# A change to a kernel

A Trainium2 kernel in raw Bass. Each change is traced through the code before it is run; then its result is given, and at the end why.

## The inputs

From the reference program:

~~~python
D_MODEL = 1024
BATCH = 1
SEQ = 256
DEPTH = 2
N_MIXERS = 2
N_EVEN = (DEPTH + 1) // 2
N_ODD = DEPTH // 2
NORM_EPS = 1e-6
RWKV_HEAD_DIM = 64
RWKV_HEADS = D_MODEL // RWKV_HEAD_DIM
LORA_DECAY = 64
LORA_AAA = 64
LORA_MV = 32
LORA_GATE = 160
LNX_EPS = 64e-5
N_SHIFT_MIX = 6
S5_GROUP = 16
S5_GROUPS = D_MODEL // S5_GROUP
S5_STATE = 64
S5_DT_MIN = 1e-3
S5_DT_MAX = 1e-1
S5_EIG_MAX = -1e-4
D_FF = 2816
N_EXPERTS = 8
TOP_K = 2
D_EXPERT = 3584
MOE_BLOCK = 256
kernel_name = 'rwkv7_s5_moe_hybrid'
~~~

The reference program's inputs, by name, type and shape:

~~~text
x: float32 [1, 256, 1024]
norm_mix: float32 [2, 1024]
norm_ffn: float32 [2, 1024]
final_norm: float32 [1024]
rwkv_mu: float32 [1, 6, 1024]
rwkv_w_rkv: float32 [1, 3, 1024, 1024]
rwkv_w0: float32 [1, 1024]
rwkv_w1: float32 [1, 1024, 64]
rwkv_w2: float32 [1, 64, 1024]
rwkv_a0: float32 [1, 1024]
rwkv_a1: float32 [1, 1024, 64]
rwkv_a2: float32 [1, 64, 1024]
rwkv_g1: float32 [1, 1024, 160]
rwkv_g2: float32 [1, 160, 1024]
rwkv_k_k: float32 [1, 1024]
rwkv_k_a: float32 [1, 1024]
rwkv_r_k: float32 [1, 16, 64]
rwkv_lnx_w: float32 [1, 1024]
rwkv_lnx_b: float32 [1, 1024]
rwkv_w_o: float32 [1, 1024, 1024]
rwkv_v0: float32 [0, 1024]
rwkv_v1: float32 [0, 1024, 32]
rwkv_v2: float32 [0, 32, 1024]
s5_lam_re: float32 [1, 64, 64]
s5_lam_im: float32 [1, 64, 64]
s5_log_step: float32 [1, 64]
s5_b_re: float32 [1, 64, 64, 16]
s5_b_im: float32 [1, 64, 64, 16]
s5_c_re: float32 [1, 64, 16, 64]
s5_c_im: float32 [1, 64, 16, 64]
s5_d: float32 [1, 1024]
s5_w_glu: float32 [1, 1024, 2048]
s5_b_glu: float32 [1, 2048]
ffn_gate: float32 [1, 1024, 2816]
ffn_up: float32 [1, 1024, 2816]
ffn_down: float32 [1, 2816, 1024]
moe_router: float32 [1, 1024, 8]
moe_gate: float32 [1, 8, 1024, 3584]
moe_up: float32 [1, 8, 1024, 3584]
moe_down: float32 [1, 8, 3584, 1024]
~~~

## The kernel

This version passes the check below. Parts that the changes do not touch are left out, as marked.

~~~python
from contextlib import ExitStack
import math
import numpy as np
import concourse.bass as bass
from concourse import mybir
F32 = mybir.dt.float32
F32R = mybir.dt.float32r
I32 = mybir.dt.int32
U32 = mybir.dt.uint32
ALU = mybir.AluOpType
ACT = mybir.ActivationFunctionType
AX_X = mybir.AxisListType.X
P = 128
D = 1024
T = 256
KC = D // P
HEADS, HD = 16, 64
FF, FE, NEXP = 2816, 3584, 8
STATES = 64
CH = 64
# ... lines 21 to 24 left out
NSQ = 16
NFFN = FF // P
NGLU = 8
T_FFN, T_GLU = NSQ, NSQ + NFFN
FM = FE // P
WIDE, NARROW = 3 * D, 2 * D
# ... lines 31 to 36 left out
C_TOK = C_IOTA + 128
C_E8 = C_TOK + 256
C_RST = C_E8 + 8
C_MAG = C_RST + 512
C_END = C_MAG + 8
# ... lines 42 to 61 left out
def build(nc, xT, prm_d, con_d, wsq, wffn, wglu, wmoe, lora1_d, lora2_d, s5p_d, s5b_d, s5c_d, rout_d, out_d):
    with ExitStack() as ctx:
        base = 16512
        usable = 229368
        def at(name, shape, dt, off_kb=None, off=None):
            o = base + (int(off_kb * 1024) if off is None else off)
            n = int(np.prod(shape[1:])) * 4
            assert o + n <= usable, (name, o, n)
            return nc.alloc_sbuf_tensor_at(name, shape, dt, offset=o)
        def sem(name):
            return ctx.enter_context(nc.semaphore(name))
        RAW = at("RAW", [P, 2, WIDE], F32, 0)
        WHI = at("WHI", [P, 2, WIDE], F32R, 24)
        WLO = at("WLO", [P, 2, WIDE], F32R, 48)
        HT = at("HT", [P, KC, T], F32, 72)
        CON = at("CON", [P, C_END], F32, 80)
# ... lines 78 to 150 left out
        RAWM = at("RAWM", [P, 2, WIDE], F32, r(0))
        XTH = at("XTH", [P, 2, D], F32R, r(24))
        XTL = at("XTL", [P, 2, D], F32R, r(32))
        XGH = at("XGH", [P, KC, P], F32R, r(40))
        XGL = at("XGL", [P, KC, P], F32R, r(44))
        MSG = at("MSG", [P, 2, P], F32, r(48))
        MHF = at("MHF", [P, 2, P], F32, r(49))
        MHH = at("MHH", [P, 2, P], F32R, r(50))
        MHL = at("MHL", [P, 2, P], F32R, r(51))
        OH = at("OH", [P, D], F32R, r(52))
        OL = at("OL", [P, D], F32R, r(56))
        SEL = at("SEL", [P, 2, P], F32R, r(60))
        SELT = at("SELT", [P, T], F32R, r(61))
        ROUT = at("ROUT", [P, KC, 8], F32, r(63))
        RT = at("RT", [P, 2, 16, 16], F32, r(64))
        POS = at("POS", [P, 2, 16], F32, r(66))
# ... lines 167 to 173 stand in the diff
        ident, ones = CON[:, C_ID:C_ID + P], CON[:, C_ONE:C_ONE + P]
        head_ones = CON[:, C_HEAD:C_HEAD + P]
# ... lines 176 to 185 left out
        def S(name):
            if name not in names:
                names[name] = sem(name)
            return names[name]
# ... lines 190 to 192 left out
            def link(ins):
                count[0] += 1
                ins.then_inc(S(name), 1)
                eng.wait_ge(S(name), start + count[0])
# ... lines 197 to 199 left out
        def _(sp):
            def load(slot, src):
                sp.dma_start(RAW[:, slot, 0:src.shape[1]], src).then_inc(S(f"w_in{slot}"), 16)
            sp.dma_start(HT[:, :, :], xT).then_inc(S("x_in"), 16)
            sp.dma_start(PRM[:, :], prm_d).then_inc(S("const_in"), 16)
            sp.dma_start(CON[:, :], con_d).then_inc(S("const_in"), 16)
            load(0, wsq[0])
            load(1, wsq[1])
            sp.dma_start(LORA1[:, :, :], lora1_d).then_inc(S("lora_in"), 16)
# ... lines 209 to 230 stand in the diff
                sp.dma_start(dst, src).then_inc(S(f"m_in{r_}"), 16)
            sp.wait_ge(S("s_prod"), 1 + 64)
            sp.wait_ge(S("s_lin"), 1 + 32)
            moe_load(0, wmoe[0])
# ... lines 235 to 271 stand in the diff
                act.activation(NT[:, :], NT[:, :], ACT.Sqrt).then_inc(S("n_std"), 1)
            act.sem_inc(S("a_used"), 2)
            act.sem_inc(S("b_used"), 2)
            act.sem_inc(S("sq_out"), 2)
            act.sem_inc(S("y_out"), 1)
# ... lines 277 to 280 left out
            def split_x(m):
                act.wait_ge(S("mixed"), 8 * (m + 1))
                if m == 2:
                    act.wait_ge(S("a_used"), 2 + 4)
                act.activation(flat(XH[:, m % 2]), flat(XT[:, :, :]), ACT.Copy).then_inc(S("x_hi"), 1)
            def project_out(m, dest):
                with act.Fori(0, 2) as i:
                    for u in range(2):
                        act.wait_ge(S("a_used"), 2 + 4 * m + 2 * i + u + 1)
# ... lines 290 to 300 left out
            act.activation(TL[64:128, :], PS[64:128, 2, 0:T], ACT.Copy).then_inc(S("lora_act"), 1)
# ... lines 302 to 311 left out
            act.wait_ge(S("kk"), 1)
# ... lines 313 to 318 stand in the diff
                act.activation(flat(WI[:, :, :]), flat(CS[:, :, :]), ACT.Exp, scale=DECAY).then_inc(S("expd"), 1)
                act.wait_ge(S("ex"), i + 1)
                act.activation(flat(WX[:, :, :]), flat(WX[:, :, :]), ACT.Exp, scale=-DECAY).then_inc(S("expd"), 1)
                for u in range(2):
                    act.wait_ge(S("t_ps"), 2 * i + u + 1)
                    for b in range(2):
                        act.activation(VB[:, u, b, :, :], PS[:, 4 * u + b, 0:384].rearrange("p (a b) -> p a b", a=3),
                                       ACT.Copy).then_inc(S("t_sb"), 1)
                for l in range(1, LEVELS):
                    for u in range(2):
                        act.wait_ge(S("y_ps"), 12 * i + 2 * l + u + 1)
                        act.activation(flat(YS[:, u]), PS[:, 4 * u + 2, :], ACT.Copy).then_inc(S("y_sb"), 1)
# ... lines 331 to 345 left out
            act.activation(flat(FH[:, :, :]), flat(T1[:, :, :]), ACT.Copy).then_inc(S("f_hi"), 1)
# ... lines 347 to 356 left out
            act.wait_ge(S("h_out"), 4)
# ... lines 358 to 372 stand in the diff
            early_hi_a(T_FFN + 1, 1, T_FFN // 2)
# ... lines 374 to 377 left out
            for u in range(2):
# ... lines 379 to 384 stand in the diff
            for n in range(2):
# ... lines 386 to 392 left out
            with act.Fori(0, KC) as i:
                act.wait_ge(S("yq_ps"), 1 + 4 * i)
                for n, (src, scale) in enumerate(((BBT[:, 0, bass.ds(i, 1), :], 1.0), (BBT[:, 1, bass.ds(i, 1), :], 1.0),
                                                  (CRE[:, bass.ds(i * P, P)], 1.0), (CRE[:, bass.ds(i * P, P)], -1.0),
                                                  (CIM[:, bass.ds(i * P, P)], -1.0))):
                    if n < 2:
                        src = src.rearrange("p a b -> p (a b)")
                    act.activation(STG[:, n, :], src, ACT.Copy, scale=scale).then_inc(S("stg"), 1)
                act.activation(USTG[:, :], HN[:, bass.ds(i, 1), :].rearrange("p a b -> p (a b)"), ACT.Copy)\
                   .then_inc(S("stg"), 1)
            act.wait_ge(S("s_y"), 1 + KC)
# ... lines 404 to 409 stand in the diff
                act.wait_ge(S("a_used"), 2 + T_GLU + 2 * i + u + 1)
# ... lines 411 to 416 left out
            for u in range(2):
# ... lines 418 to 423 stand in the diff
            act.wait_ge(S("top"), 1)
            act.activation(RT[:, :, 7, 0:1], RT[:, :, 6, 0:1], ACT.Exp).then_inc(S("gate_exp"), 1)
# ... lines 426 to 468 stand in the diff
        def _(pe):
            def three(out, w, col, xh, xl, k_count=KC, first=True, last=True):
                mm = None
                for k in range(k_count):
                    wh = WHI[:, w, col + k * P:col + (k + 1) * P]
                    wl = WLO[:, w, col + k * P:col + (k + 1) * P]
                    for n, (a, b) in enumerate(((wh, xh(k)), (wh, xl(k)), (wl, xh(k)))):
                        mm = pe.matmul(out, a, b, start=first and k == 0 and n == 0,
                                       stop=last and k == k_count - 1 and n == 2)
                return mm
# ... lines 479 to 483 left out
            pe.sem_inc(S("yq_ps"), 1)
            pe.wait_ge(S("const_in"), 32)
# ... lines 486 to 492 stand in the diff
                    mm.then_inc(S("a_used"), 1)
# ... lines 494 to 520 left out
            def head_sums(src, bank, done):
                for j in range(KC):
                    mm = pe.matmul(half(bank + j // 2, j % 2), head_ones, src[:, j, :], start=True, stop=True)
                mm.then_inc(S(done), 1)
# ... lines 525 to 530 stand in the diff
# ... lines 531 to 569 left out
                for c in range(4):
                    b, po = c // 2, c % 2 * CH
                    tok, cols = slice(po, po + CH), slice(po, po + CH)
# ... lines 573 to 628 left out
# ... lines 629 to 644 stand in the diff
                    mm = three(half(u, h), u, h * D, lambda k: FH[:, k, :], lambda k: FL[:, k, :])
                mm.then_inc(S("a_used"), 1)
            def ffn_down(t, u, first):
                pe.wait_ge(S("b_lo"), t + 1)
# ... lines 649 to 659 left out
            with pe.Fori(1, NFFN // 2) as i:
                for u in range(2):
                    ffn_gate_up(i, u, True)
# ... lines 663 to 668 stand in the diff
# ... lines 669 to 672 left out
            with pe.Fori(0, KC) as i:
# ... lines 674 to 684 left out
                def read_out(q):
                    rows, cols = slice(32 * q, 32 * q + 32), slice(32 * q, 32 * q + 32)
# ... lines 687 to 698 left out
# ... lines 699 to 707 stand in the diff
                    mm = three(half(u, h), u, h * D, lambda k: FH[:, k, :], lambda k: FL[:, k, :])
                mm.then_inc(S("a_used"), 1)
# ... lines 710 to 712 left out
            with pe.Fori(1, NGLU // 2) as i:
# ... lines 714 to 719 stand in the diff
# ... lines 720 to 736 left out
# ... lines 737 to 748 stand in the diff
                for n in range(2):
                    for m, (x, w) in enumerate(((MHH, WHI), (MHH, WLO), (MHL, WHI))):
# ... lines 751 to 815 stand in the diff
            def norm(n, gain, dest):
                dve.wait_ge(S("n_sum"), n + 1)
                ts(NT[:, :], half(7, 0), 1.0 / D, NORM_EPS, ALU.mult, ALU.add).then_inc(S("n_var"), 1)
# ... lines 819 to 823 left out
            for name in ("s_g", "s_lin", "s_y", "h_moe", "o_lo"):
                dve.sem_inc(S(name), 1)
# ... lines 826 to 828 left out
            tt(XX[:, :, :], HNP[:, :, 0:T], HNP[:, :, 1:T + 1], ALU.subtract).then_inc(S("xx"), 1)
# ... lines 830 to 854 left out
            ts(flat(T2[:, :, :]), banks4, 1e-24, None, ALU.max).then_inc(S("kk"), 1)
# ... lines 856 to 859 left out
# ... lines 860 to 865 stand in the diff
                dve.tensor_tensor_scan(flat(CS[:, :, :]), CON[:, C_RST:C_RST + 512], flat(SG[:, pair, :]), 0.0,
                                       ALU.mult, ALU.add).then_inc(S("cs"), 1)
                dve.wait_ge(S("cs"), i + 1)
                tt(flat(WX[:, :, :]), flat(CS[:, :, :]), flat(SG[:, pair, :]), ALU.subtract).then_inc(S("ex"), 1)
# ... lines 870 to 977 left out
            link(tt(q(15), q(15), q(14), ALU.subtract))
# ... lines 979 to 992 stand in the diff
            early_lo_a(T_FFN + 1, 1)
            lo_b(0, 0, RAW[:, 0, :])
# ... lines 995 to 997 left out
            for u in range(2):
                ffn_step(NFFN // 2 - 1, u, False)
# ... lines 1000 to 1005 stand in the diff
            link(tt(tiles(PT1), tiles(BRE), coef(9), ALU.mult))
            link(tt(tiles(PT2), tiles(BIM), coef(15), ALU.mult))
            tt(BBR[:, :], PT1[:, :], PT2[:, :], ALU.subtract).then_inc(S("bb"), 1)
# ... lines 1009 to 1015 left out
            with dve.Fori(0, KC) as i:
                def table(x, q_):
                    return x[:, bass.ds(4 * i + q_, 1), :].to_broadcast([P, 2, T])
                for q_ in range(4):
# ... lines 1020 to 1028 left out
                    tt(SA[:, v, 1, :], SA[:, v, 1, :], SB_[:, v, 0, :], ALU.subtract).then_inc(S("s_rot"), 1)
# ... lines 1030 to 1035 left out
                hn = HN[:, bass.ds(i, 1), :].rearrange("p a b -> p (a b)")
# ... lines 1037 to 1042 stand in the diff
                stt(FHF[:, u, :], half(u, 0), prm("glu_a", t), FSG[:, u, :], ALU.add, ALU.mult).then_inc(S("g_mul"), 1)
                if ahead:
# ... lines 1045 to 1053 left out
            for u in range(2):
# ... lines 1055 to 1060 stand in the diff
            dve.wait_ge(S("logits"), 2)
            iota8 = CON[:, C_E8:C_E8 + 8]
# ... lines 1063 to 1072 left out
            dve.memset(GCOL[:, :, :], 0.0).then_inc(S("mask"), 1)
            dve.wait_ge(S("mask"), 1)
            dve.memset(GCOL[:, :, :], 0.0).then_inc(S("top"), 1)
# ... lines 1076 to 1085 left out
            for b in range(2):
# ... lines 1087 to 1089 left out
                link(ts(POS[:, b, 8:16], POS[:, b, 0:8], -float(P), None, ALU.add))
            v = lambda n, w=8: OV[0:1, n, 0:w]
# ... lines 1092 to 1150 stand in the diff
        def _(pool):
# ... lines 1152 to 1157 left out
            pool.sem_inc(S("s_prod"), 1)
            pool.wait_ge(S("xx"), 1)
            mix(XL0, 3, 1)
# ... lines 1161 to 1166 stand in the diff
            pool.wait_ge(S("p_zero"), 2)
            with pool.Fori(0, 4) as i:
                pair = bass.ds(2 * i, 2)
                pool.wait_ge(S("y_out"), 1 + 2 * i)
                pool.wait_ge(S("expd"), 3 * i + 2)
                tt(flat(BT[:, :, :]), flat(AG[:, pair, :]), flat(WI[:, :, :]), ALU.mult).then_inc(S("hat_p"), 1)
                tt(flat(KT[:, :, :]), flat(KQ[:, pair, :]), flat(WI[:, :, :]), ALU.mult).then_inc(S("hat_p"), 1)
                pool.tensor_copy(flat(VS[:, :, :]), flat(VV[:, pair, :])).then_inc(S("hat_p"), 1)
# ... lines 1175 to 1191 left out
            pool.wait_ge(S("f_lo"), 1)
# ... lines 1193 to 1198 stand in the diff
            magic = CON[:, C_MAG:C_MAG + 1].unsqueeze(2).to_broadcast([P, 4, T])
            quarter = CON[:, C_MAG + 1:C_MAG + 2].unsqueeze(2).to_broadcast([P, 4, T])
            step = chain(pool, "table_chain")
            for i in range(8):
# ... lines 1203 to 1210 left out
                tt(COS[:, four, :], TA, TB, ALU.subtract).then_inc(S("table"), 1)
                pool.wait_ge(S("table"), i + 1)
# ... lines 1213 to 1218 stand in the diff
                    v = q % 2
                    pool.wait_ge(S("s_g"), 1 + 8 * i + 2 * q + 2)
                    pool.wait_ge(S("yq_ps"), 1 + 4 * i if q < 2 else 4 * i + q)
                    pool.wait_ge(S("trig"), 2)
# ... lines 1223 to 1228 stand in the diff
    g = {k: np.asarray(v) for k, v in inputs.items()}
    col = lambda v: v.reshape(KC, P).T
# ... lines 1231 to 1234 left out
    def columns(w):
# ... lines 1236 to 1241 stand in the diff
    lora2 = np.zeros((P, 3, D), np.float32)
# ... lines 1243 to 1252 left out
    arrays = {
        "xT": g["x"][0].T.reshape(KC, P, T).transpose(1, 0, 2),
        "prm": np.stack([col(v) for v in vectors], axis=1).reshape(P, -1),
        "con": shape_constants(),
# ... lines 1257 to 1263 stand in the diff
        "s5p": np.stack([by_state(g["s5_lam_re"][0]), by_state(g["s5_lam_im"][0]), by_state(steps)], axis=1),
# ... lines 1265 to 1276 left out
~~~

## The check

Each version is built for the chip and then run in the instruction-level simulator with its race detector on. The run must end, and the outputs must be finite and agree with the reference within bounds. A version can fail by a data race, a semaphore race, a deadlock, NaN or inf, wrong values, a read of memory that it has not written, or a refusal by the build. The simulator fills memory that was never written with NaN and refuses most reads of bytes that still belong to an earlier tile. The race detector takes semaphore waits and drains, with what follows from them, as order. Queue order serves between TensorE's matmuls and transposes, except in the row-tile case below; on another engine it does not order a compute instruction's write after an earlier compute instruction's read, whatever the distance. It also counts as data races, when nothing orders them, two engines on one PSUM bank and 32-partition quadrant, reads included; two matmuls from different row tiles of one tiling mode into one bank and quadrant; and two Pool instructions in which different Q7 cores both read or both write the same 16 partitions, the cores being counted from each operand's start partition. A wait on an engine's compute instruction covers its earlier compute instructions. Most reads of SBUF or PSUM bytes last written under another tensor's name are refused, padding included.

## Change 1, to the kernel above

~~~diff
--- before.py
+++ after.py
@@ -167,7 +167,7 @@
         GAT = at("GAT", [P, 2, 16], F32, off=r(66) * 1024 + 128)
         GSL = at("GSL", [P, 1], F32, off=r(66) * 1024 + 256)
         GCOL = at("GCOL", [P, 2, 1], F32, off=r(66) * 1024 + 384)
-        META = at("META", [1, 8], I32, off=r(66) * 1024 + 320)
+        META = at("META", [1, 24], I32, off=r(66) * 1024 + 416)
         OV = at("OV", [P, 16, 8], F32, off=r(66) * 1024 + 512)
         IDX = at("IDX", [P, 2, 8], U32, r(67))
         PS = ctx.enter_context(nc.psum_tensor("PS", [P, 8, 512], F32))
@@ -209,22 +209,35 @@
             sp.dma_start(LORA2[:, :, :], lora2_d).then_inc(S("lora_in"), 16)
             with sp.Fori(1, NSQ // 2) as i:
                 for u in range(2):
-                    sp.wait_ge(S("a_lo"), 2 * i + u - 1)
+                    sp.wait_ge(S("a_lo"), 2 * (2 * i + u - 1))
                     load(u, wsq[2 * i + u])
+            def early_out():
+                sp.wait_ge(S("out_ready"), 1)
+                sp.dma_start(out_d, HT[:, :, :]).then_inc(S("out_sent"), 16)
+                sp.wait_ge(S("out_sent"), 16)
+            if UPTO < 2:
+                return early_out()
             for u in range(2):
-                sp.wait_ge(S("a_lo"), T_FFN + u - 1)
+                sp.wait_ge(S("a_lo"), 2 * (T_FFN + u - 1))
                 load(u, wffn[u])
             with sp.Fori(1, NFFN // 2) as i:
                 for u in range(2):
                     sp.wait_ge(S("b_lo"), 2 * i + u - 1)
                     load(u, wffn[2 * i + u])
+            if UPTO < 4:
+                return early_out()
             for u in range(2):
                 sp.wait_ge(S("b_lo"), NFFN + u - 1)
                 load(u, wglu[u])
             with sp.Fori(1, NGLU // 2) as i:
                 for u in range(2):
-                    sp.wait_ge(S("a_lo"), T_GLU + 2 * i + u - 1)
+                    sp.wait_ge(S("a_lo"), 2 * (T_GLU + 2 * i + u - 1))
                     load(u, wglu[2 * i + u])
+            if UPTO < 5:
+                sp.wait_ge(S("out_ready"), 1)
+                sp.dma_start(out_d, HT[:, :, :]).then_inc(S("out_sent"), 16)
+                sp.wait_ge(S("out_sent"), 16)
+                return
             def moe_load(r_, src, wait=None):
                 slot = (r_ + 2) % 4
                 dst = RAW[:, slot, :] if slot < 2 else RAWM[:, slot - 2, :]
@@ -235,37 +248,36 @@
             moe_load(1, wmoe[1])
             sp.dma_start(ROUT[:, :, :], rout_d).then_inc(S("rout_in"), 16)
             for r_ in (2, 3):
-                sp.wait_ge(S("a_lo"), T_GLU + NGLU)
+                sp.wait_ge(S("a_lo"), 2 * (T_GLU + NGLU))
                 moe_load(r_, wmoe[r_])
-            def expert_loads(b, first, row):
+            sp.wait_ge(S("meta"), 1)
+            last_block = sp.value_load(META[0:1, 0:1], min_val=NEXP - 1, max_val=NEXP + 2)
+            def block_loads(b, first):
+                ex = sp.value_load(META[0:1, bass.ds(b + 1, 1)], min_val=0, max_val=NEXP - 1)
                 with sp.Fori(first, FM // 4) as g:
                     for r_ in range(4):
                         sp.wait_ge(S("b_lo"), NFFN + b * FM + 4 * g + r_ - 3)
-                        moe_load(r_, wmoe[row + 4 * g + r_])
-            expert_loads(0, 1, 0)
-            with sp.Fori(1, NEXP) as e:
-                expert_loads(e, 0, e * FM)
-            sp.wait_ge(S("meta"), 1)
-            n_over = sp.value_load(META[0:1, 0:1], min_val=0, max_val=3)
-            with sp.If(n_over > 0):
-                with sp.Fori(0, n_over) as k:
-                    ex = sp.value_load(META[0:1, bass.ds(k + 1, 1)], min_val=0, max_val=NEXP - 1)
-                    expert_loads(k + NEXP, 0, ex * FM)
+                        moe_load(r_, wmoe[ex * FM + 4 * g + r_])
+            block_loads(0, 1)
+            with sp.Fori(1, last_block + 1) as b:
+                block_loads(b, 0)
             sp.wait_ge(S("n_out"), 5)
             sp.dma_start(out_d, HN[:, :, :]).then_inc(S("out_sent"), 16)
             sp.wait_ge(S("out_sent"), 16)
         @block.scalar
         def _(act):
-            def hi_a(t, width, slot, src, landed, value):
-                act.wait_ge(landed, value)
-                act.wait_ge(S("a_used"), t + 1)
-                act.activation(WHI[:, slot, 0:NARROW], src[:, 0:NARROW], ACT.Copy).then_inc(S("a_hi"), 1)
+            def hi_a(t, h, slot, src, landed, value):
+                if h == 0:
+                    act.wait_ge(landed, value)
+                    act.wait_ge(S("a_used"), t + 1)
+                act.activation(WHI[:, slot, h * D:(h + 1) * D], src[:, h * D:(h + 1) * D], ACT.Copy).then_inc(S("a_hi"), 1)
             def hi_b(b, slot, src, landed, value):
                 act.wait_ge(landed, value)
                 act.wait_ge(S("b_used"), b + 1)
                 act.activation(WHI[:, slot, NARROW:WIDE], src[:, NARROW:WIDE], ACT.Copy).then_inc(S("b_hi"), 1)
-            def early_hi_a(t, u, half_t):
-                hi_a(t, NARROW, u, RAW[:, u, :], S(f"w_in{u}"), 16 * (half_t + 1))
+            def early_hi_a(t, u, half_t, halves=(0, 1)):
+                for h in halves:
+                    hi_a(t, h, u, RAW[:, u, :], S(f"w_in{u}"), 16 * (half_t + 1))
             def norm(n, sq):
                 act.activation(flat(sq[:, :, :]), flat(HT[:, :, :]), ACT.Square).then_inc(S("n_sq"), 1)
                 act.wait_ge(S("n_var"), n + 1)
@@ -313,6 +325,8 @@
             act.activation(flat(T1[:, :, :]), flat(KK[:, :, :]), ACT.Square).then_inc(S("kk_sq"), 1)
             act.wait_ge(S("kk"), 2)
             act.activation(flat(T2[:, :, :]), flat(T2[:, :, :]), ACT.Sqrt).then_inc(S("kk_norm"), 1)
+            if UPTO < 1:
+                return
             with act.Fori(0, 4) as i:
                 act.wait_ge(S("cs"), i + 1)
                 act.activation(flat(WD[:, :, :]), flat(CS[:, :, :]), ACT.Exp, scale=-DECAY).then_inc(S("expd"), 1)
@@ -358,15 +372,19 @@
             norm(1, SQB)
             act.wait_ge(S("n_out"), 2)
             act.activation(flat(FH[:, :, :]), flat(HN[:, :, :]), ACT.Copy).then_inc(S("f_hi"), 1)
+            if UPTO < 2:
+                return
             def early_hi_b(t, u, half_t):
                 hi_b(t, u, RAW[:, u, :], S(f"w_in{u}"), 16 * (T_FFN // 2 + half_t + 1))
             def ffn_step(i, u, ahead):
                 act.wait_ge(S("a_used"), 2 + T_FFN + 2 * i + u + 1)
                 act.activation(FSG[:, u, :], half(u, 0), ACT.Silu).then_inc(S("f_silu"), 1)
+                if ahead:
+                    early_hi_a(T_FFN + 2 * i + u + 2, u, T_FFN // 2 + i + 1, (0,))
                 act.wait_ge(S("f_mul"), 2 * i + u + 1)
                 act.activation(FHH[:, u, :], FHF[:, u, :], ACT.Copy).then_inc(S("f_hh"), 1)
                 if ahead:
-                    early_hi_a(T_FFN + 2 * i + u + 2, u, T_FFN // 2 + i + 1)
+                    early_hi_a(T_FFN + 2 * i + u + 2, u, T_FFN // 2 + i + 1, (1,))
                 if ahead or u == 0:
                     early_hi_b(2 * i + u + 1, 1 - u, i + u)
             early_hi_a(T_FFN, 0, T_FFN // 2)
@@ -379,6 +397,8 @@
                 ffn_step(NFFN // 2 - 1, u, False)
             act.wait_ge(S("h_out"), 5)
             norm(2, SQB)
+            if UPTO < 3:
+                return
             act.wait_ge(S("table"), 8)
             act.activation(flat(SIN[:, :, :]), flat(SIN[:, :, :]), ACT.Sin, scale=TWO_PI).then_inc(S("trig"), 1)
             act.activation(flat(COS[:, :, :]), flat(COS[:, :, :]), ACT.Sin, scale=TWO_PI).then_inc(S("trig"), 1)
@@ -404,6 +424,8 @@
             act.activation(flat(HN[:, :, :]), flat(HN[:, :, :]), ACT.Gelu_apprx_tanh).then_inc(S("gelu"), 1)
             act.wait_ge(S("gelu"), 1)
             act.activation(flat(FH[:, :, :]), flat(HN[:, :, :]), ACT.Copy).then_inc(S("f_hi"), 1)
+            if UPTO < 4:
+                return
             early_hi_a(T_GLU, 0, T_GLU // 2)
             early_hi_a(T_GLU + 1, 1, T_GLU // 2)
             def glu_step(i, u, ahead):
@@ -418,6 +440,8 @@
                 glu_step(NGLU // 2 - 1, u, False)
             act.wait_ge(S("h_out"), 5 + NGLU)
             norm(3, SQB)
+            if UPTO < 5:
+                return
             for b in range(2):
                 act.wait_ge(S("xt_ps"), b + 1)
                 act.activation(XTH[:, b, :], flat(PS[:, 2 * b:2 * b + 2, :]), ACT.Copy).then_inc(S("xt_hi"), 1)
@@ -426,43 +450,59 @@
             def moe_src(r_):
                 slot = (r_ + 2) % 4
                 return RAW[:, slot, :] if slot < 2 else RAWM[:, slot - 2, :]
-            def moe_hi_a(b, g, r_):
-                hi_a(T_GLU + NGLU + b * FM + 4 * g + r_, WIDE, r_ % 2, moe_src(r_), S(f"m_in{r_}"),
+            def moe_hi_a(b, g, r_, h):
+                hi_a(T_GLU + NGLU + b * FM + 4 * g + r_, h, r_ % 2, moe_src(r_), S(f"m_in{r_}"),
                      (b * (FM // 4) + g + 1) * 16)
             def moe_hi_b(b, g, r_):
                 hi_b(NFFN + b * FM + 4 * g + r_, r_ % 2, moe_src(r_), S(f"m_in{r_}"), (b * (FM // 4) + g + 1) * 16)
-            def step(b, g, r_, last):
+            def step(b, g, r_, ahead_a=True, ahead_b=True, between=None):
                 u = r_ % 2
                 act.wait_ge(S("a_used"), 2 + T_GLU + NGLU + b * FM + 4 * g + r_ + 1)
                 act.activation(MSG[:, u, :], PS[:, u, 0:P], ACT.Silu).then_inc(S("m_silu"), 1)
-                act.wait_ge(S("m_mul"), b * FM + 4 * g + r_ + 1)
-                act.activation(MHH[:, u, :], MHF[:, u, :], ACT.Copy).then_inc(S("m_hh"), 1)
-                if not (last and r_ >= 2):
-                    moe_hi_a(b, g + (r_ + 2) // 4, (r_ + 2) % 4)
-                if not (last and r_ == 3):
+                if ahead_a:
+                    moe_hi_a(b, g + (r_ + 2) // 4, (r_ + 2) % 4, 0)
+                if between:
+                    between()
+                act.wait_ge(S("ht_ps"), b * FM + 4 * g + r_ + 1)
+                act.activation(MHH[:, u, :], PS[:, u, T:T + P], ACT.Copy).then_inc(S("m_hh"), 1)
+                if ahead_a:
+                    moe_hi_a(b, g + (r_ + 2) // 4, (r_ + 2) % 4, 1)
+                if ahead_b:
                     moe_hi_b(b, g + (r_ + 1) // 4, (r_ + 1) % 4)
-            def expert(b):
-                moe_hi_a(b, 0, 0)
-                act.wait_ge(S("selt_ps"), b + 1)
-                act.activation(SELT[:, :], PS[:, 0, 0:T], ACT.Copy).then_inc(S("selt"), 1)
+            def gathered(b):
                 act.wait_ge(S("xg_ps"), b + 1)
                 act.activation(flat(XGH[:, :, :]), flat(PS[:, 4:6, :]), ACT.Copy).then_inc(S("xg_hi"), 1)
-                moe_hi_a(b, 0, 1)
-                moe_hi_b(b, 0, 0)
-                with act.Fori(0, FM // 4 - 1) as g:
+            def block_of_slots(b, last):
+                for r_ in (2, 3):
+                    step(b, 0, r_)
+                act.wait_ge(S("selt_ps"), b + 1)
+                act.activation(SELT[:, :], PS[:, 4, 0:T], ACT.Copy).then_inc(S("selt"), 1)
+                with act.Fori(1, FM // 4 - 1) as g:
                     for r_ in range(4):
-                        step(b, g, r_, False)
+                        step(b, g, r_)
+                g = FM // 4 - 1
                 for r_ in range(4):
-                    step(b, FM // 4 - 1, r_, True)
+                    if last:
+                        step(b, g, r_, r_ < 2, r_ < 3)
+                    else:
+                        step(b, g, r_, between=(lambda: gathered(b + 1)) if r_ == 3 else None)
                 act.wait_ge(S("b_used"), 2 + NFFN + (b + 1) * FM)
                 act.activation(OH[:, :], flat(PS[:, 2:4, :]), ACT.Copy, scale=GSL[:, 0:1]).then_inc(S("o_hi"), 1)
-            with act.Fori(0, NEXP) as e:
-                expert(e)
+                if not last:
+                    step(b + 1, 0, 0)
+                    step(b + 1, 0, 1)
+            for r_ in range(2):
+                moe_hi_a(0, 0, r_, 0)
+                moe_hi_a(0, 0, r_, 1)
+            moe_hi_b(0, 0, 0)
+            gathered(0)
+            step(0, 0, 0)
+            step(0, 0, 1)
             act.wait_ge(S("meta"), 1)
-            n_over = act.value_load(META[0:1, 0:1], min_val=0, max_val=3)
-            with act.If(n_over > 0):
-                with act.Fori(0, n_over) as k:
-                    expert(k + NEXP)
+            last_block = act.value_load(META[0:1, 0:1], min_val=NEXP - 1, max_val=NEXP + 2)
+            with act.Fori(0, last_block) as b:
+                block_of_slots(b, False)
+            block_of_slots(last_block, True)
             act.wait_ge(S("moe_end"), 1)
             norm(4, SQB)
         @block.tensor
@@ -486,7 +526,7 @@
             norm(0, XX)
             def project(m, count=4):
                 def item(t, u):
-                    pe.wait_ge(S("a_lo"), t + 1)
+                    pe.wait_ge(S("a_lo"), 2 * (t + 1))
                     pe.wait_ge(S("sq_out"), t + 1)
                     for h in range(2):
                         mm = three(half(u, h), u, h * D, lambda k: XH[:, m % 2, k, :], lambda k: XLO[:, m % 2, k, :])
@@ -525,6 +565,8 @@
             pe.wait_ge(S("kk_sq"), 1)
             pe.wait_ge(S("sig"), 8)
             head_sums(T1, 4, "kk_sum")
+            if UPTO < 1:
+                return
             pe.wait_ge(S("sig"), 16)
             with pe.Fori(0, 4) as i:
                 pe.wait_ge(S("hat"), 2 * i + 2)
@@ -629,16 +671,18 @@
             pe.wait_ge(S("f_lo"), 1)
             for t in range(12, 16):
                 u = t % 2
-                pe.wait_ge(S("a_lo"), t + 1)
+                pe.wait_ge(S("a_lo"), 2 * (t + 1))
                 if t >= 14:
                     pe.wait_ge(S("h_out"), t - 13)
                 for h in range(2):
                     mm = three(half(u, h), u, h * D, lambda k: FH[:, k, :], lambda k: FL[:, k, :])
                 mm.then_inc(S("a_used"), 1)
             norm(1, SQB)
+            if UPTO < 2:
+                return
             def ffn_gate_up(i, u, wait_bank):
                 t = 2 * i + u
-                pe.wait_ge(S("a_lo"), T_FFN + t + 1)
+                pe.wait_ge(S("a_lo"), 2 * (T_FFN + t + 1))
                 if wait_bank:
                     pe.wait_ge(S("f_mul"), t - 1)
                 for h in range(2):
@@ -663,6 +707,8 @@
                     ffn_down(2 * i + u - 1, 1 - u, False)
             ffn_down(NFFN - 1, 1, False)
             norm(2, SQB)
+            if UPTO < 3:
+                return
             for n, src in enumerate((BBR, BBI)):
                 pe.wait_ge(S("bb"), n + 1)
                 if n == 0:
@@ -699,9 +745,11 @@
                 drive(3)
                 read_out(2)
                 read_out(3)
+            if UPTO < 4:
+                return
             def glu(i, u, wait_bank):
                 t = 2 * i + u
-                pe.wait_ge(S("a_lo"), T_GLU + t + 1)
+                pe.wait_ge(S("a_lo"), 2 * (T_GLU + t + 1))
                 if wait_bank:
                     pe.wait_ge(S("g_mul"), t - 1)
                 for h in range(2):
@@ -714,6 +762,8 @@
                 for u in range(2):
                     glu(i, u, True)
             norm(3, SQB)
+            if UPTO < 5:
+                return
             pe.wait_ge(S("n_out"), 4)
             pe.wait_ge(S("rout_in"), 16)
             for b in range(2):
@@ -737,12 +787,19 @@
             pe.wait_ge(S("xt_lo"), 2)
             def gate_up(b, g, r_, wait_bank=True):
                 u = r_ % 2
-                pe.wait_ge(S("a_lo"), T_GLU + NGLU + b * FM + 4 * g + r_ + 1)
+                pe.wait_ge(S("a_lo"), 2 * (T_GLU + NGLU + b * FM + 4 * g + r_ + 1))
                 if wait_bank:
-                    pe.wait_ge(S("m_mul"), b * FM + 4 * g + r_ - 1)
-                for h in range(2):
-                    mm = three(PS[:, u, h * P:(h + 1) * P], u, h * D, lambda k: XGH[:, k, :], lambda k: XGL[:, k, :])
+                    pe.wait_ge(S("m_hl"), b * FM + 4 * g + r_ - 1)
+                for k in range(KC):
+                    w = slice(k * T, (k + 1) * T)
+                    for n, (x, y) in enumerate(((XGH, WHI), (XGH, WLO), (XGL, WHI))):
+                        mm = pe.matmul(PS[:, u, 0:T], x[:, k, :], y[:, u, w], start=k == 0 and n == 0,
+                                       stop=k == KC - 1 and n == 2)
                 mm.then_inc(S("a_used"), 1)
+            def turn(b, g, r_):
+                u = r_ % 2
+                pe.wait_ge(S("m_mul"), b * FM + 4 * g + r_ + 1)
+                pe.transpose(PS[:, u, T:T + P], MHF[:, u, :], ident).then_inc(S("ht_ps"), 1)
             def down(b, item, u, first=False, last=False):
                 pe.wait_ge(S("b_lo"), NFFN + b * FM + item + 1)
                 pe.wait_ge(S("m_hl"), b * FM + item + 1)
@@ -751,65 +808,89 @@
                         mm = pe.matmul(PS[:, 2 + n, :], x[:, u, :], w[:, u, NARROW + n * 512:NARROW + (n + 1) * 512],
                                        start=first and m == 0, stop=last and m == 2, skip_group_check=True)
                 mm.then_inc(S("b_used"), 1)
-            def expert(b):
+            def gather(b):
                 pe.wait_ge(S("sel"), 3 * b + 3)
-                pe.wait_ge(S("h_moe"), 1 + b)
-                for n in range(2):
-                    pe.transpose(PS[:, 0, n * P:(n + 1) * P], SEL[:, n, :].bitcast(F32), ident)
-                for n in range(2):
-                    mm = pe.matmul(PS[:, 1, 0:1], SEL[:, n, :].bitcast(F32), GCOL[:, n, :], start=n == 0, stop=n == 1)
-                mm.then_inc(S("selt_ps"), 1)
                 for src, bank in ((XTH, 4), (XTL, 6)):
                     for k in range(KC):
                         for n in range(2):
                             mm = pe.matmul(PS[:, bank + k // 4, k % 4 * P:(k % 4 + 1) * P], src[:, n, k * P:(k + 1) * P],
                                            SEL[:, n, :], start=n == 0, stop=n == 1)
                 mm.then_inc(S("xg_ps"), 1)
-                pe.wait_ge(S("xg_hi"), b + 1)
-                pe.wait_ge(S("xg_lo"), b + 1)
-                pe.wait_ge(S("selt"), b + 1)
-                pe.wait_ge(S("gsl"), b + 1)
-                gate_up(b, 0, 0, False)
-                gate_up(b, 0, 1, False)
+            def slots_back(b):
+                for n in range(2):
+                    pe.transpose(PS[:, 4, n * P:(n + 1) * P], SEL[:, n, :].bitcast(F32), ident)
+                for n in range(2):
+                    mm = pe.matmul(PS[:, 5, 0:1], SEL[:, n, :].bitcast(F32), GCOL[:, n, :], start=n == 0, stop=n == 1)
+                mm.then_inc(S("selt_ps"), 1)
+            def block_of_slots(b, last):
                 pe.wait_ge(S("o_lo"), 1 + b)
                 down(b, 0, 0, first=True)
+                turn(b, 0, 1)
                 for r_ in (2, 3):
                     gate_up(b, 0, r_)
                     down(b, r_ - 1, (r_ - 1) % 2)
-                with pe.Fori(1, FM // 4) as g:
+                    turn(b, 0, r_)
+                pe.wait_ge(S("h_moe"), 1 + b)
+                pe.wait_ge(S("xg_lo"), b + 1)
+                pe.wait_ge(S("xg_hi"), b + 1)
+                slots_back(b)
+                with pe.Fori(1, FM // 4 - 1) as g:
                     for r_ in range(4):
                         gate_up(b, g, r_)
                         down(b, 4 * g + r_ - 1, (r_ - 1) % 2)
-                down(b, FM - 1, 1, last=True)
+                        turn(b, g, r_)
+                g = FM // 4 - 1
+                for r_ in range(4):
+                    gate_up(b, g, r_)
+                    down(b, 4 * g + r_ - 1, (r_ - 1) % 2)
+                    if r_ == 3 and not last:
+                        pe.wait_ge(S("selt"), b + 1)
+                        pe.wait_ge(S("gsl"), b + 1)
+                        gather(b + 1)
+                    turn(b, g, r_)
+                if not last:
+                    pe.wait_ge(S("xg_hi"), b + 2)
+                    pe.wait_ge(S("xg_lo"), b + 2)
+                    down(b, FM - 1, 1, last=True)
+                    gate_up(b + 1, 0, 0)
+                    turn(b + 1, 0, 0)
+                    gate_up(b + 1, 0, 1)
+                else:
+                    down(b, FM - 1, 1, last=True)
                 pe.wait_ge(S("o_hi"), b + 1)
                 pe.wait_ge(S("o_lo"), 1 + b + 1)
                 for n in range(KC):
                     pe.matmul(half(4 + n // 2, n % 2), OH[:, n * P:(n + 1) * P], SELT[:, :], start=True, stop=False)
                     mm = pe.matmul(half(4 + n // 2, n % 2), OL[:, n * P:(n + 1) * P], SELT[:, :], start=False, stop=True)
                 mm.then_inc(S("scat_ps"), 1)
-            with pe.Fori(0, NEXP) as e:
-                expert(e)
+            gather(0)
+            pe.wait_ge(S("xg_hi"), 1)
+            pe.wait_ge(S("xg_lo"), 1)
+            gate_up(0, 0, 0, False)
+            turn(0, 0, 0)
+            gate_up(0, 0, 1, False)
             pe.wait_ge(S("meta"), 1)
-            n_over = pe.value_load(META[0:1, 0:1], min_val=0, max_val=3)
-            with pe.If(n_over > 0):
-                with pe.Fori(0, n_over) as k:
-                    expert(k + NEXP)
+            last_block = pe.value_load(META[0:1, 0:1], min_val=NEXP - 1, max_val=NEXP + 2)
+            with pe.Fori(0, last_block) as b:
+                block_of_slots(b, False)
+            block_of_slots(last_block, True)
             norm(4, SQB)
         @block.vector
         def _(dve):
             link = chain(dve, "dve_chain")
             tt, ts, stt = dve.tensor_tensor, dve.tensor_scalar, dve.scalar_tensor_tensor
             banks0, banks4 = flat(PS[:, 0:4, :]), flat(PS[:, 4:8, :])
-            def lo_a(t, width, slot, src):
-                dve.wait_ge(S("a_hi"), t + 1)
-                tt(WLO[:, slot, 0:NARROW], src[:, 0:NARROW], WHI[:, slot, 0:NARROW].bitcast(F32), ALU.subtract)\
-                    .then_inc(S("a_lo"), 1)
+            def lo_a(t, h, slot, src):
+                dve.wait_ge(S("a_hi"), 2 * t + h + 1)
+                cols = slice(h * D, (h + 1) * D)
+                tt(WLO[:, slot, cols], src[:, cols], WHI[:, slot, cols].bitcast(F32), ALU.subtract).then_inc(S("a_lo"), 1)
             def lo_b(b, slot, src):
                 dve.wait_ge(S("b_hi"), b + 1)
                 tt(WLO[:, slot, NARROW:WIDE], src[:, NARROW:WIDE], WHI[:, slot, NARROW:WIDE].bitcast(F32), ALU.subtract)\
                     .then_inc(S("b_lo"), 1)
-            def early_lo_a(t, u):
-                lo_a(t, NARROW, u, RAW[:, u, :])
+            def early_lo_a(t, u, halves=(0, 1)):
+                for h in halves:
+                    lo_a(t, h, u, RAW[:, u, :])
             def split_f(n, src):
                 dve.wait_ge(S("f_hi"), n)
                 tt(flat(FL[:, :, :]), flat(src[:, :, :]), flat(FH[:, :, :]).bitcast(F32), ALU.subtract).then_inc(S("f_lo"), 1)
@@ -860,6 +941,8 @@
             link(stt(T1[:, :, :], AG[:, :, :], -1.0, prm("k_a"), ALU.add, ALU.mult))
             link(stt(flat(KQ[:, :, :]), flat(T1[:, :, :]), 1.0, flat(KQ[:, :, :]), ALU.add, ALU.mult))
             link(tt(flat(AG[:, :, :]), flat(AG[:, :, :]), flat(KK[:, :, :]), ALU.mult))
+            if UPTO < 1:
+                return
             with dve.Fori(0, 4) as i:
                 pair = bass.ds(2 * i, 2)
                 dve.wait_ge(S("y_out"), 1 + 2 * i)
@@ -979,14 +1062,20 @@
             link(tt(q(15), q(15), q(16), ALU.mult))
             norm(1, "ffn0", HN[:, :, :])
             split_f(2, HN)
+            if UPTO < 2:
+                if UPTO >= 1:
+                    dve.sem_inc(S("out_ready"), 1)
+                return
             def ffn_step(i, u, ahead):
                 t = 2 * i + u
                 dve.wait_ge(S("f_silu"), t + 1)
                 tt(FHF[:, u, :], FSG[:, u, :], half(u, 1), ALU.mult).then_inc(S("f_mul"), 1)
+                if ahead:
+                    early_lo_a(T_FFN + t + 2, u, (0,))
                 dve.wait_ge(S("f_hh"), t + 1)
                 tt(FHL[:, u, :], FHF[:, u, :], FHH[:, u, :].bitcast(F32), ALU.subtract).then_inc(S("f_hl"), 1)
                 if ahead:
-                    early_lo_a(T_FFN + t + 2, u)
+                    early_lo_a(T_FFN + t + 2, u, (1,))
                 if ahead or u == 0:
                     lo_b(t + 1, 1 - u, RAW[:, 1 - u, :])
             early_lo_a(T_FFN, 0)
@@ -1000,6 +1089,9 @@
             dve.wait_ge(S("b_used"), 2 + NFFN)
             tt(flat(HT[:, :, :]), flat(HT[:, :, :]), banks4, ALU.add).then_inc(S("h_out"), 1)
             norm(2, "mix1", HN[:, :, :])
+            if UPTO < 3:
+                dve.sem_inc(S("out_ready"), 1)
+                return
             dve.wait_ge(S("b_in"), 32)
             tiles = lambda x: x[:, :].rearrange("p (j c) -> p j c", c=32)
             coef = lambda n: S5T[:, n, :].unsqueeze(2).to_broadcast([P, 32, 32])
@@ -1037,6 +1129,9 @@
                 stt(hn, hn, prm("s5_d", i), PS[:, 2, 0:T], ALU.mult, ALU.add).then_inc(S("s_y"), 1)
             dve.wait_ge(S("gelu"), 1)
             split_f(3, HN)
+            if UPTO < 4:
+                dve.sem_inc(S("out_ready"), 1)
+                return
             def glu_step(i, u, ahead):
                 t = 2 * i + u
                 dve.wait_ge(S("g_sig"), t + 1)
@@ -1055,6 +1150,9 @@
                 glu_step(NGLU // 2 - 1, u, False)
             dve.wait_ge(S("h_out"), 5 + NGLU)
             norm(3, "ffn1", HN[:, :, :])
+            if UPTO < 5:
+                dve.sem_inc(S("out_ready"), 1)
+                return
             for b in range(2):
                 dve.wait_ge(S("xt_hi"), b + 1)
                 tt(XTL[:, b, :], flat(PS[:, 2 * b:2 * b + 2, :]), XTH[:, b, :].bitcast(F32), ALU.subtract).then_inc(S("xt_lo"), 1)
@@ -1092,59 +1190,82 @@
             link(ts(v(0), PS[0:1, 5, 16:24], float(P), None, ALU.is_gt))
             link(dve.tensor_tensor_scan(v(1), CON[0:1, C_ONE:C_ONE + 8], v(0), 0.0, ALU.mult, ALU.add))
             link(tt(v(1), v(1), v(0), ALU.mult))
-            link(dve.tensor_reduce(v(2, 1), v(0), AX_X, ALU.add))
+            link(dve.tensor_reduce(OV[0:1, 4, 0:1], v(0), AX_X, ALU.add))
+            link(ts(OV[0:1, 4, 0:1], OV[0:1, 4, 0:1], float(NEXP - 1), None, ALU.add))
             for k in range(3):
                 link(ts(v(3), v(1), float(k + 1), None, ALU.is_equal))
                 link(tt(v(3), v(3), CON[0:1, C_E8:C_E8 + 8], ALU.mult))
-                link(dve.tensor_reduce(OV[0:1, 2, k + 1:k + 2], v(3), AX_X, ALU.add))
-            dve.tensor_copy(META[0:1, 0:4], OV[0:1, 2, 0:4]).then_inc(S("meta"), 1)
+                link(dve.tensor_reduce(OV[0:1, 2, k:k + 1], v(3), AX_X, ALU.add))
+            link(ts(OV[0:1, 2, 4:7], OV[0:1, 2, 0:3], float(NEXP), None, ALU.add))
+            link(dve.tensor_copy(META[0:1, 0:1], OV[0:1, 4, 0:1]))
+            link(dve.tensor_copy(META[0:1, 1:9], CON[0:1, C_E8:C_E8 + 8]))
+            link(dve.tensor_copy(META[0:1, 9:12], OV[0:1, 2, 0:3]))
+            link(dve.tensor_copy(META[0:1, 12:20], CON[0:1, C_E8:C_E8 + 8]))
+            dve.tensor_copy(META[0:1, 20:23], OV[0:1, 2, 4:7]).then_inc(S("meta"), 1)
             iota = CON[:, C_IOTA:C_IOTA + P]
             def moe_src(r_):
                 slot = (r_ + 2) % 4
                 return RAW[:, slot, :] if slot < 2 else RAWM[:, slot - 2, :]
-            def moe_lo_a(b, g, r_):
-                lo_a(T_GLU + NGLU + b * FM + 4 * g + r_, WIDE, r_ % 2, moe_src(r_))
-            def moe_lo_b(b, g, r_):
-                lo_b(NFFN + b * FM + 4 * g + r_, r_ % 2, moe_src(r_))
-            def step(b, g, r_, last):
+            def moe_lo_a(b, g, r_, h):
+                lo_a(T_GLU + NGLU + b * FM + 4 * g + r_, h, r_ % 2, moe_src(r_))
+            def step(b, g, r_, ahead=True, between=None):
                 u = r_ % 2
                 dve.wait_ge(S("m_silu"), b * FM + 4 * g + r_ + 1)
                 tt(MHF[:, u, :], MSG[:, u, :], PS[:, u, P:2 * P], ALU.mult).then_inc(S("m_mul"), 1)
+                if ahead:
+                    moe_lo_a(b, g + (r_ + 2) // 4, (r_ + 2) % 4, 0)
+                if between:
+                    between()
                 dve.wait_ge(S("m_hh"), b * FM + 4 * g + r_ + 1)
-                tt(MHL[:, u, :], MHF[:, u, :], MHH[:, u, :].bitcast(F32), ALU.subtract).then_inc(S("m_hl"), 1)
-                if not (last and r_ >= 2):
-                    moe_lo_a(b, g + (r_ + 2) // 4, (r_ + 2) % 4)
-                if not (last and r_ == 3):
-                    moe_lo_b(b, g + (r_ + 1) // 4, (r_ + 1) % 4)
-            def expert(b, col):
+                tt(MHL[:, u, :], PS[:, u, T:T + P], MHH[:, u, :].bitcast(F32), ALU.subtract).then_inc(S("m_hl"), 1)
+                if ahead:
+                    moe_lo_a(b, g + (r_ + 2) // 4, (r_ + 2) % 4, 1)
+            def select(b):
+                col = dve.value_load(META[0:1, bass.ds(b + 12, 1)], min_val=0, max_val=2 * NEXP - 1)
                 dve.tensor_copy(GCOL[:, :, :], GAT[:, :, bass.ds(col, 1)]).then_inc(S("sel"), 1)
                 for n in range(2):
                     ts(SEL[:, n, :], iota, POS[:, n, bass.ds(col, 1)], None, ALU.is_equal).then_inc(S("sel"), 1)
-                moe_lo_a(b, 0, 0)
-                dve.wait_ge(S("selt_ps"), b + 1)
-                dve.tensor_copy(GSL[:, :], PS[:, 1, 0:1]).then_inc(S("gsl"), 1)
+            def gathered(b):
                 dve.wait_ge(S("xg_ps"), b + 1)
                 dve.tensor_copy(flat(XGL[:, :, :]), flat(PS[:, 6:8, :])).then_inc(S("xg_lo"), 1)
-                moe_lo_a(b, 0, 1)
-                moe_lo_b(b, 0, 0)
-                with dve.Fori(0, FM // 4 - 1) as g:
+            def block_of_slots(b, last):
+                for r_ in (2, 3):
+                    step(b, 0, r_)
+                dve.wait_ge(S("selt_ps"), b + 1)
+                dve.tensor_copy(GSL[:, :], PS[:, 5, 0:1]).then_inc(S("gsl"), 1)
+                if not last:
+                    select(b + 1)
+                with dve.Fori(1, FM // 4 - 1) as g:
                     for r_ in range(4):
-                        step(b, g, r_, False)
+                        step(b, g, r_)
+                g = FM // 4 - 1
                 for r_ in range(4):
-                    step(b, FM // 4 - 1, r_, True)
+                    if last:
+                        step(b, g, r_, r_ < 2)
+                    else:
+                        step(b, g, r_, between=(lambda: gathered(b + 1)) if r_ == 3 else None)
                 dve.wait_ge(S("o_hi"), b + 1)
                 stt(OL[:, :], flat(PS[:, 2:4, :]), GSL[:, 0:1], OH[:, :].bitcast(F32), ALU.mult, ALU.subtract)\
                     .then_inc(S("o_lo"), 1)
+                if not last:
+                    step(b + 1, 0, 0)
+                    step(b + 1, 0, 1)
                 dve.wait_ge(S("scat_ps"), b + 1)
                 tt(flat(HT[:, :, :]), flat(HT[:, :, :]), banks4, ALU.add).then_inc(S("h_moe"), 1)
                 dve.wait_ge(S("h_moe"), 1 + b + 1)
-            with dve.Fori(0, NEXP) as e:
-                expert(e, e)
-            n_over = dve.value_load(META[0:1, 0:1], min_val=0, max_val=3)
-            with dve.If(n_over > 0):
-                with dve.Fori(0, n_over) as k:
-                    ex = dve.value_load(META[0:1, bass.ds(k + 1, 1)], min_val=0, max_val=NEXP - 1)
-                    expert(k + NEXP, ex + NEXP)
+            dve.wait_ge(S("meta"), 1)
+            select(0)
+            for r_ in range(2):
+                moe_lo_a(0, 0, r_, 0)
+                moe_lo_a(0, 0, r_, 1)
+            gathered(0)
+            step(0, 0, 0)
+            step(0, 0, 1)
+            dve.wait_ge(S("meta"), 1)
+            last_block = dve.value_load(META[0:1, 0:1], min_val=NEXP - 1, max_val=NEXP + 2)
+            with dve.Fori(0, last_block) as b:
+                block_of_slots(b, False)
+            block_of_slots(last_block, True)
             dve.sem_inc(S("moe_end"), 1)
             norm(4, "final", HN[:, :, :])
         @block.gpsimd
@@ -1161,6 +1282,8 @@
             mix(XL1, 4, 2)
             pool.wait_ge(S("lora_mm"), 1)
             mix(XL0, 5, 3)
+            if UPTO < 1:
+                return
             pool.wait_ge(S("a_used"), 2 + 12)
             pool.memset(P1[:, :, :], 0.0).then_inc(S("p_zero"), 1)
             pool.memset(UU[:, :, :], 0.0).then_inc(S("p_zero"), 1)
@@ -1193,6 +1316,8 @@
             pool.dma_start(S5P[:, :, :], s5p_d).then_inc(S("s5_in"), 16)
             pool.dma_start(BRE[:, :], s5b_d[0]).then_inc(S("b_in"), 16)
             pool.dma_start(BIM[:, :], s5b_d[1]).then_inc(S("b_in"), 16)
+            if UPTO < 2:
+                return
             TA, TB = CRE[:, :].rearrange("p (a t) -> p a t", a=4), CIM[:, :].rearrange("p (a t) -> p a t", a=4)
             tok = CON[:, C_TOK:C_TOK + T].unsqueeze(1).to_broadcast([P, 4, T])
             pool.wait_ge(S("p_dve"), 2)
@@ -1213,6 +1338,8 @@
             pool.wait_ge(S("table"), 8)
             pool.dma_start(CRE[:, :], s5c_d[0]).then_inc(S("c_in"), 16)
             pool.dma_start(CIM[:, :], s5c_d[1]).then_inc(S("c_in"), 16)
+            if UPTO < 3:
+                return
             pool.wait_ge(S("trig"), 2)
             with pool.Fori(0, KC) as i:
                 for q in range(4):
@@ -1223,6 +1350,21 @@
                     for x, table in ((SPC, COS), (SPS, SIN)):
                         tt(x[:, v, :, :], SGS[:, v, :, :], table[:, bass.ds(4 * i + q, 1), :].to_broadcast([P, 2, T]),
                            ALU.mult).then_inc(S("s_prod"), 1)
+            if UPTO < 5:
+                return
+            def moe_lo_b(b, g, r_):
+                slot = (r_ + 2) % 4
+                src = RAW[:, slot, :] if slot < 2 else RAWM[:, slot - 2, :]
+                pool.wait_ge(S("b_hi"), NFFN + b * FM + 4 * g + r_ + 1)
+                tt(WLO[:, r_ % 2, NARROW:WIDE], src[:, NARROW:WIDE], WHI[:, r_ % 2, NARROW:WIDE].bitcast(F32), ALU.subtract)\
+                    .then_inc(S("b_lo"), 1)
+            pool.wait_ge(S("meta"), 1)
+            last_block = pool.value_load(META[0:1, 0:1], min_val=NEXP - 1, max_val=NEXP + 2)
+            with pool.Fori(0, last_block + 1) as b:
+                with pool.Fori(0, FM // 4) as g:
+                    for r_ in range(4):
+                        moe_lo_b(b, g, r_)
+UPTO = 9
 def kernel(**inputs):
     import concourse.bacc as bacc
     from concourse.bass_utils import run_bass_kernel_spmd
@@ -1236,6 +1378,9 @@
         return w.reshape(KC, P, -1, P).transpose(2, 1, 0, 3).reshape(-1, P, KC * P)
     def ffn_items(gate, up, down):
         return np.concatenate([columns(gate), columns(up), down.reshape(-1, P, D)], axis=2)
+    def expert_items(gate, up, down):
+        pair = np.stack([columns(gate).reshape(-1, P, KC, P), columns(up).reshape(-1, P, KC, P)], axis=3)
+        return np.concatenate([pair.reshape(-1, P, 2 * D), down.reshape(-1, P, D)], axis=2)
     rkvo = np.concatenate([columns(g["rwkv_w_rkv"][0][n]) for n in range(3)] + [columns(g["rwkv_w_o"][0])])
     glu = columns(g["s5_w_glu"][0])
     lora1 = np.concatenate([g["rwkv_w1"][0], g["rwkv_a1"][0], g["rwkv_g1"][0]], axis=1)
@@ -1257,7 +1402,7 @@
         "wsq": rkvo.reshape(NSQ, 2, P, D).transpose(0, 2, 1, 3).reshape(NSQ, P, 2 * D),
         "wffn": ffn_items(g["ffn_gate"][0], g["ffn_up"][0], g["ffn_down"][0]),
         "wglu": np.concatenate([glu[:KC], glu[KC:]], axis=2),
-        "wmoe": np.concatenate([ffn_items(g["moe_gate"][0, e], g["moe_up"][0, e], g["moe_down"][0, e])
+        "wmoe": np.concatenate([expert_items(g["moe_gate"][0, e], g["moe_up"][0, e], g["moe_down"][0, e])
                                 for e in range(NEXP)]),
         "lora1": lora1.reshape(KC, P, 288).transpose(1, 0, 2),
         "lora2": lora2,
~~~

### Trace

1. Hunks in diff order.
- META moves to byte 416 and widens to [1,24].
- SP: a_lo waits are doubled; early exits under `UPTO` appear; the MoE loads become `block_loads`, driven by META.
- ACT: `hi_a` splits into two halves of 1024 columns; MoE steps read MHH from PSUM after `ht_ps`; `block_of_slots` overlaps blocks.
- PE: `gate_up` makes XGH stationary and streams WHI 256 wide into `PS[:, u, 0:T]`; `turn` transposes MHF into `PS[:, u, T:T + P]`; `gather` and `slots_back` use banks 4 to 7.
- DVE: `lo_a` in halves, `select`, `gathered`, and a new META table. The MoE `lo_b` leaves DVE.
- Pool: gains the MoE `moe_lo_b`, incrementing b_lo.
- Host: `UPTO = 9`, and gate/up columns are interleaved per k.

2. META. 24 words are 96 bytes, 416 to 512, and OV starts at 512; GCOL holds 384 to 392. The table index b + 12 reaches 10 + 12 = 22, and word 22 is written by `META[0:1, 20:23]`. The loads use b + 1 up to 11, written by `META[0:1, 9:12]`. Every reader shown waits meta first. Word 23 has no reader.

3. Half counting. Does item t get both halves before PE uses it? DVE waits `2 * t + h + 1` on a_hi, increments a_lo twice per item, and PE waits `2 * (t + 1)`. For t = 0 that is 2. SP for item 2 waits 2*(2+0-1) = 2, so both halves of item 0 are read. Half 1 on ACT has no wait of its own, but half 0's a_used wait covers the whole slot. `UPTO = 9` makes every early exit false.

4. Banks 0 and 1. Silu reads after a_used, the multiply after m_silu, `turn` writes after m_mul, ACT reads after ht_ps, and DVE reads after m_hh. The next `gate_up` on that bank, item n, waits m_hl ≥ n - 1, which is item n - 2 done. For (b+1, 0, 0) the value is (b+1)*28 - 1, item 26 of the block. All accesses to the bank are in one chain. The transpose clears the bank's bits, but the gate/up sums are already closed by then.

5. Shapes. `matmul(PS[:, u, 0:T], x[:, k, :], y[:, u, w])` gives slots by 256 columns. The host's `stack(..., axis=3)` places gate then up inside each k's 256, so columns 0:P are gate and P:2P up. The transpose brings the hidden dimension to the partitions for `down`.

6. Banks 4 to 7. `slots_back(b)` waits h_moe ≥ 1 + b, which follows the scatter add of block b - 1, and xg_hi and xg_lo. `gather(b + 1)` waits selt and gsl, so the reads of banks 4 and 5 have ended. The scatter waits xg_hi and xg_lo of b + 2 earlier in PE's program. `select(b + 1)` overwrites SEL only after selt_ps.

7. Could the overlap deadlock? At r_ = 3 PE runs gate_up, down, gather(b+1), then turn. ACT does Silu, then `gathered`, then waits ht_ps; DVE multiplies, then `gathered`, then waits m_hh. The gather needs nothing from either after those points. In block b + 1, `down(b, 0)` waits o_lo, which DVE gives before step(b+1, 0, 0). `turn(b, 0, 1)` comes before `slots_back`'s h_moe wait, so DVE can reach the scatter add. The cycle does not close.

8. Moving `lo_b` to Pool changes what b_lo proves. SP's reload of a raw slot waits only `sp.wait_ge(S("b_lo"), NFFN + b * FM + 4 * g + r_ - 3)`. With b_lo on DVE, the item's a_lo came earlier on the same engine. Does Pool's b_lo still follow DVE's a_lo reads of RAW?
Take a middle item m. Pool waits b_hi(m). ACT issues it at the end of step m - 1, after ht_ps(m-1). `turn(m-1)` waits m_mul(m-1), which follows a_lo(m) on DVE. So it is ordered for m ≥ 1; m = 1 uses m_mul(0), after both prologue `moe_lo_a` items. At a block boundary the steps are in the same order.

9. Now m = 0 of block 0. ACT's prologue runs `moe_hi_a(0, 0, r_, 0)` and `(…, 1)` for both items, then `moe_hi_b(0, 0, 0)` directly. Its waits are m_in0 ≥ 16 and b_used ≥ NFFN + 1, which FFN already met; the hi_a waits are m_in0 and m_in1 ≥ 16 and a_used of GLU items. None waits on a MoE a_lo. Pool then needs only meta ≥ 1 and b_hi ≥ NFFN + 1, and raises b_lo to NFFN + 1 = 23.
SP, in `block_loads(0, 1)` with g = 1, r_ = 0, waits b_lo ≥ 22 + 0 + 4 - 3 = 23, then DMAs `wmoe[4]` into slot (0+2)%4 = 2, that is `RAWM[:, 0, :]`.
DVE, after meta, runs `select(0)` and then `moe_lo_a(0, 0, 0, 0)` and `(…, 1)`, reading `RAWM[:, 0, 0:NARROW]`.

10. Does another wait order them? SP's META wait precedes DVE's lo_a, since meta is incremented before `select(0)`. SP's last a_lo wait, `2 * (T_GLU + NGLU)`, covers GLU only. ACT's meta wait and `gathered(0)` come after `moe_hi_b(0, 0, 0)`, and Pool's meta wait is likewise earlier than the DVE read. No edge from DVE's read reaches the DMA. The DMA write of RAWM slot 0 is therefore unordered with the DVE read. The Trainium skill describes the engines as independent and synchronised only through semaphores.

11. Remaining places. Pool's write of WLO's third part follows b_hi, which waits b_used for the earlier `down`. The b_lo increments move from DVE to Pool across meta, so they do not mix. The MoE down matmuls wait b_lo as before.

12. Weighing. The counts, banks and block overlap hold; one missing edge remains, for the first MoE item only. It is a property of the waits, so a detector that takes semaphore waits and drains, with what follows from them, as order is expected to meet it on any schedule, whether or not the bytes are really overwritten in time. The forecast is a data race between SP's load of item 4 into `RAWM[:, 0, :]` and DVE's `lo_a` of item 0.

Verdict before the run: it fails with a data race (chance of passing: 10 in 100).

### Result

The version failed with a data race.

~~~text
RaceCondition: Single-core race (core 0)
WRITE(RAWM_125) without proper synchronization with prior op READ(RAWM_125) which is DVE instruction #775, but this WRITE is only synchronized with DVE instructions through #771. The current op is SDMA packets on HWDGE queue of SP (qSPDynamicHW) engines 0,1,2,3,4,5,6,7,8,9,10,11,12,13,14,15 (#56 on engine 0).
Prior Instruction I-5639 : DVE TensorTensor wait:S[a_hi]>=93 out=[dt.float32r@WLO_51_set:[[6144, 128], [1, 1024]]] in=[dt.float32@RAWM_125_set:[[6144, 128], [1, 1024]], dt.float32@WHI_50_set:[[6144, 128], [1, 1024]]] op=AluOpType.subtract  update:S[a_lo]++1
Current Instruction I-296 :  SP DMACopy out=[dt.float32@RAWM_125_set:[[6144, 128], [1, 3072]], R64[SP_bcreg0_lo:SP_bcreg0_hi]] in=[dt.float32@in_wmoe_set:R[SP_tmp_294][[3072, 128], [1, 3072]], R64[SP_bcreg0_lo:SP_bcreg0_hi]] queue=qSPDynamicHW mode=Copy oob_is_err=True cce_op=AluOpType.bypass single_packet=False ant_dge_precooked=True  update:S[m_in0]+=16
~~~

## Trying a fix

Steps 8 to 10 found this fault. The read that waits `a_hi` >= 93 = 2 * 46 + 1 is the first half of MoE item 0; DVE #775 lies beyond #771, all that the `RAWM_125` load is synchronized with. A wait on `a_lo` in `block_loads` supplies the edge for every reused slot.

~~~diff
--- before.py
+++ after.py
@@ -257,4 +257,5 @@
                 with sp.Fori(first, FM // 4) as g:
                     for r_ in range(4):
+                        sp.wait_ge(S("a_lo"), 2 * (T_GLU + NGLU + b * FM + 4 * g + r_ - 3))
                         sp.wait_ge(S("b_lo"), NFFN + b * FM + 4 * g + r_ - 3)
                         moe_load(r_, wmoe[ex * FM + 4 * g + r_])
~~~

The first reload now waits `a_lo` >= 2 * (46 + 1) = 94, so both DVE halves of item 0 have finished; `b_lo` still covers Pool and, through `b_hi`, ACT. Later loads wait for the item four places back, which needs no newer load, so no cycle is expected. All `a_lo` increments come from DVE in order. The remaining risk is a second fault in the large block overlap that the early race hid, or a left-out line. Chance of passing: 82 in 100.

The patched version passed the check.

The run confirms that the `a_lo` wait supplies the missing edge and that the block overlap passes with it; the patched version was not run on a chip. The patch cures the fault. It gives up only the freedom to reload a slot before DVE's two `lo_a` reads, which was the fault itself. By step 8's argument the wait adds nothing for later items, but no run tested that alone.

## Why change 1 failed

A DMA may overwrite a buffer that compute instructions read only after waits or explicit drains that together cover each engine's last such read of it. Before the change one wait on `b_lo` was enough, because `moe_lo_b` ran on DVE after the single `moe_lo_a` read of its item.

The rule is the checker's: semaphore waits order engines. The Trainium skill's architecture page also calls unsynchronised access to one memory a real hazard, so a chip has no guarantee; actual corruption is not run, and timing may hide it.

The trace in hindsight. Steps 8 to 10 decided the case and hold: Pool's `b_lo` no longer proves DVE's read of item 0, and the `meta` wait comes too early to replace it.

Step 8's claim that m ≥ 1 is ordered through `turn` and `m_mul` is not tested by the failing run. The patched version adds the `a_lo` wait for every item that `block_loads` loads, so its pass does not test the claim either.

The block overlap of steps 6 and 7 stands unchanged in the patched version, which passed the simulator. Step 3's two increments per item and step 9's 22 earlier `b_lo` increments rest partly on calls in left-out lines; the waits that decide the race are printed.

To carry over. When a read of a reloaded buffer moves to another engine, check that the reload's waits still cover the reads left behind, the prologue's first item above all, where the steady-state chain of waits has not begun.
